# A change to a kernel

A Trainium2 kernel in Tile. Each change is traced through the code before it is run; then its result is given, and at the end why.

## The inputs

From the reference program:

~~~python
D_MODEL = 2048
BATCH = 1
SEQ = 256
DEPTH = 1
HEAD_DIM = 128
N_HEADS_DSA = 8
N_HEADS_MOBA = 8
KV_LATENT = 256
IDX_HEADS = 16
IDX_DIM = 64
DSA_TOPK_MAX = 256
MOBA_BLOCK = 256
MOBA_TOPK_MAX = 3
N_MEM = 256
N_HEADS_MEM = 4
D_FF = -(-8 * D_MODEL // (3 * 256)) * 256
ATTN_Q_BLOCK = 128
MOBA_Q_BLOCK = 64
DSA_WIDTH = N_HEADS_DSA * HEAD_DIM
MOBA_WIDTH = N_HEADS_MOBA * HEAD_DIM
MEM_WIDTH = N_HEADS_MEM * HEAD_DIM
SPLIT_SIZES = (DSA_WIDTH, KV_LATENT, IDX_HEADS * IDX_DIM, IDX_DIM, IDX_HEADS,
               MOBA_WIDTH, MOBA_WIDTH, MOBA_WIDTH, D_MODEL, D_MODEL)
IN_WIDTH = sum(SPLIT_SIZES)
ALPHA = (2.0 * DEPTH) ** 0.25
BETA = (8.0 * DEPTH) ** -0.25
LN_EPS = 1e-5
kernel_name = 'hybrid_dsa_moba_gated_deepnorm'
_drawn_inputs = setup_inputs
def setup_inputs(seed: int = 0) -> dict:
    key = jax.random.key(seed)
    ks = jax.random.split(key, 20)
    f32 = jnp.float32
    def nrm(k, shape, scale):
        return jax.random.normal(k, shape, f32) * scale
    v_off = sum(SPLIT_SIZES[:7])
    col_scale = jnp.ones((IN_WIDTH,), f32).at[v_off:v_off + MOBA_WIDTH].set(BETA)
    kv_scale = jnp.ones((2 * MEM_WIDTH,), f32).at[MEM_WIDTH:].set(BETA)
    return {
        'x': nrm(ks[0], (BATCH, SEQ, D_MODEL), 1.0),
        'mem': nrm(ks[1], (BATCH, N_MEM, D_MODEL), 1.0),
        'w_in': nrm(ks[2], (DEPTH, D_MODEL, IN_WIDTH), D_MODEL ** -0.5) * col_scale,
        'b_gate': nrm(ks[3], (DEPTH, 2, D_MODEL), 0.02),
        'kv_norm_g': 1.0 + nrm(ks[4], (DEPTH, KV_LATENT), 0.02),
        'idx_k_norm_g': 1.0 + nrm(ks[5], (DEPTH, IDX_DIM), 0.02),
        'idx_k_norm_b': nrm(ks[6], (DEPTH, IDX_DIM), 0.02),
        'w_uk': nrm(ks[7], (DEPTH, N_HEADS_DSA, HEAD_DIM, KV_LATENT), HEAD_DIM ** -0.5),
        'w_uv': nrm(ks[8], (DEPTH, N_HEADS_DSA, KV_LATENT, HEAD_DIM), BETA * KV_LATENT ** -0.5),
        'w_o_dsa': nrm(ks[9], (DEPTH, DSA_WIDTH, D_MODEL), BETA * DSA_WIDTH ** -0.5),
        'w_o_moba': nrm(ks[10], (DEPTH, MOBA_WIDTH, D_MODEL), BETA * MOBA_WIDTH ** -0.5),
        'w_out': nrm(ks[11], (DEPTH, D_MODEL, D_MODEL), BETA * D_MODEL ** -0.5),
        'w_q_mem': nrm(ks[12], (DEPTH, D_MODEL, MEM_WIDTH), D_MODEL ** -0.5),
        'w_kv_mem': nrm(ks[13], (DEPTH, D_MODEL, 2 * MEM_WIDTH), D_MODEL ** -0.5) * kv_scale,
        'w_o_mem': nrm(ks[14], (DEPTH, MEM_WIDTH, D_MODEL), BETA * MEM_WIDTH ** -0.5),
        'w_ffn_in': nrm(ks[15], (DEPTH, D_MODEL, 2 * D_FF), BETA * D_MODEL ** -0.5),
        'w_ffn_out': nrm(ks[16], (DEPTH, D_FF, D_MODEL), BETA * D_FF ** -0.5),
        'ln_g': 1.0 + nrm(ks[17], (DEPTH, 3, D_MODEL), 0.02),
        'ln_b': nrm(ks[18], (DEPTH, 3, D_MODEL), 0.02),
    }
def setup_inputs(seed=0):
    import zlib
    import numpy as np
    out = dict(_drawn_inputs(seed))
    spreads = {}
    factors = {'b_gate': 8.0, 'kv_norm_g': 8.0, 'idx_k_norm_g': 8.0, 'idx_k_norm_b': 8.0}
    for name, (base, spread) in spreads.items():
        noise = np.random.default_rng([zlib.crc32(name.encode()), seed]).standard_normal(out[name].shape)
        drawn = base * np.exp(spread * noise) if base else spread * noise
        out[name] = __import__('jax').numpy.asarray(drawn.astype(out[name].dtype))
    for name, factor in factors.items():
        out[name] = (out[name] * factor).astype(out[name].dtype)
    return out
~~~

## The kernel

This version passes the check below.

~~~python
from contextlib import ExitStack, nullcontext
import numpy as np
import concourse.bass as bass
import concourse.tile as tile
from concourse import mybir
from concourse._compat import with_exitstack
from concourse.masks import make_identity
F32 = mybir.dt.float32
F32R = mybir.dt.float32r
AF = mybir.ActivationFunctionType
ALU = mybir.AluOpType
AX = mybir.AxisListType
P = 128
S = 256
NT = S // P
D = 2048
ND = D // P
HD = 128
NH = 8
LAT = 256
IH = 16
IDIM = 64
TOPK = min(256, S // 4)
NMH = 4
DFF = 5632
C_QD, C_KV, C_QI = 0, 1024, 1280
C_KI, C_QM, C_KM, C_VM = 2304, 2384, 3408, 4432
C_GA, C_GB = 5456, 7504
ALPHA = float(2.0 ** 0.25)
EPS = 1e-5
SCALE = float(HD ** -0.5)
BIG = 1e30
TAKEN = -3e38
KC = 2
NTURN = 2
W = 512
class Side:
    def __init__(self):
        self.queue = []
    def add(self, gen):
        self.queue.append(gen)
    def step(self, n=1):
        while n > 0 and self.queue:
            try:
                next(self.queue[0])
                n -= 1
            except StopIteration:
                self.queue.pop(0)
    def finish(self):
        while self.queue:
            self.step(1)
@with_exitstack
def trunk(ctx: ExitStack, tc: tile.TileContext, a, out: bass.AP):
    nc = tc.nc
    const = ctx.enter_context(tc.tile_pool(name="const", bufs=1))
    big = ctx.enter_context(tc.tile_pool(name="big", bufs=14))
    stream = ctx.enter_context(tc.tile_pool(name="stream", bufs=3))
    work = ctx.enter_context(tc.tile_pool(name="work", bufs=2))
    acc = ctx.enter_context(tc.tile_pool(name="acc", bufs=4, space=bass.MemoryType.PSUM))
    aux = ctx.enter_context(tc.tile_pool(name="aux", bufs=4, space=bass.MemoryType.PSUM))
    dram = ctx.enter_context(tc.tile_pool(name="dram", bufs=6, space=bass.MemoryType.DRAM))
    side = Side()
    last = [None]
    lows = []
    later = []
    def flush():
        for g in list(later):
            try:
                next(g)
            except StopIteration:
                later.remove(g)
    count = [0]
    def nm(s):
        count[0] += 1
        return f"{s}_{count[0]}"
    def b8(dtype=F32R):
        return big.tile([P, D], dtype, tag="b8", name=nm("b8"))
    def ps_aux(dtype=F32):
        return aux.tile([P, W], dtype, tag="aux", name=nm("aux"))
    def ps_acc():
        return acc.tile([P, W], F32, tag="acc", name=nm("acc"))
    def stage(dtype=F32):
        return work.tile([P, W], dtype, tag="stage", name=nm("stage"), bufs=4)
    def f(ap):
        return ap.bitcast(F32)
    class Quad:
        def __init__(self, k=4, t=256):
            self.t = b8()
            self.mixed = False
            self.hi = self.t[:, :1024].rearrange("p (k t) -> p k t", k=k)
            self.lo = self.t[:, 1024:].rearrange("p (k t) -> p k t", k=k)
    def split(hi, lo, src, eng=None):
        nc.scalar.activation(hi, src, AF.Copy)
        return (eng or nc.vector).tensor_tensor(lo, src, f(hi), op=ALU.subtract)
    def behind():
        return tc.issue_after(lows[-1].ins) if lows else nullcontext()
    ident = const.tile([P, P], F32, name="ident")
    make_identity(nc, ident)
    identr = const.tile([P, P], F32R, name="identr")
    nc.vector.tensor_copy(identr, ident)
    mhalf = const.tile([P, 1], F32, name="mhalf")
    nc.gpsimd.memset(mhalf, -0.5)
    dist, dsel = [], []
    for tt in range(NT):
        k = P * (tt + 1)
        di = const.tile([P, k], F32, name=f"dist{tt}")
        nc.gpsimd.iota(di, pattern=[[-1, k]], base=tt * P, channel_multiplier=1,
                       allow_small_or_imprecise_dtypes=True)
        nc.gpsimd.affine_select(out=di, in_=di, pattern=[[-1, k]], compare_op=ALU.is_ge, fill=BIG,
                                base=tt * P, channel_multiplier=1)
        dist.append(di)
        dsel.append(const.tile([P, k], F32, name=f"dsel{tt}"))
    def row_of(src, n, name):
        t = const.tile([P, n], F32, name=name)
        nc.sync.dma_start(t, src.partition_broadcast(P))
        return t
    def bias_chunk(src):
        t = work.tile([P, W], F32, tag="bias", name=nm("bias"), bufs=3)
        nc.sync.dma_start(t, src.partition_broadcast(P))
        return t
    def rstd(dst, var, scale):
        nc.gpsimd.tensor_scalar(dst, var, scale, EPS, op0=ALU.mult, op1=ALU.add)
        nc.gpsimd.tensor_tensor(dst, dst, mhalf, op=ALU.pow)
    def to_quad(q, tt, src):
        p = ps_aux()
        for i in range(4):
            nc.tensor.transpose(p[:, i * P:(i + 1) * P], src[:, i * P:(i + 1) * P], ident)
        sl = slice(tt * P, (tt + 1) * P)
        pv = p.rearrange("p (k t) -> p k t", k=4)
        split(q.hi[:, :, sl], q.lo[:, :, sl], pv)
    def later_quad(q, tt, src):
        to_quad(q, tt, src)
        yield
    def turn(q, src, mixed=True):
        q.mixed = mixed
        yield from turned(q.hi, q.lo, src, mixed)
    def turned(hi, lo, src, mixed):
        n = src.shape[0]
        t = work.tile([P, S // 32, P], F32, tag="turn", name=nm("turn"), bufs=NTURN)[:, :n // 32]
        for i in range(4):
            nc.sync.dma_start(t[32 * i:32 * i + 32], src[:, i * P:(i + 1) * P].rearrange("(t i) c -> i t c", i=32))
        yield
        tr = work.tile([P, 4, S], F32, tag="tr", name=nm("tr"))[:, :, :n]
        v = t.rearrange("p t (j k) -> p k t j", k=4) if mixed else t.rearrange("p t (k j) -> p k t j", k=4)
        with behind():
            for i in range(4):
                nc.vector.transpose(tr[:, i, :], v[:, i])
        nc.scalar.activation(hi, tr, AF.Copy)
        yield
        nc.vector.tensor_tensor(lo, tr, f(hi), op=ALU.subtract)
    def spill():
        return dram.tile([S, W], F32, tag="spill", name=nm("spill"))
    def keep(d, tt, src):
        nc.sync.dma_start(d[tt * P:(tt + 1) * P, :], src)
    def chunk_in(pieces, c, n, held=False, mixed=False, fine=None, eng=None):
        raw = stream.tile([P, KC, W], F32, tag="raw", name=nm("raw"), bufs=5)
        at = 0
        for w in pieces:
            m = w.shape[1]
            if mixed:
                g = c * KC // 4
                rows = w[g * W:(g + 1) * W, :].rearrange("(p k) n -> p k n", k=4)[:, c * KC % 4:c * KC % 4 + KC, :]
            else:
                rows = w[c * KC * P:(c + 1) * KC * P, :].rearrange("(k p) n -> p k n", p=P)
            for k in ([slice(i, i + 1) for i in range(KC)] if fine else [slice(0, KC)]):
                last[0] = nc.sync.dma_start(raw[:, k, at:at + m], rows[:, k, :])
                if fine:
                    next(fine, None)
            at += m
        t = b8() if held else stream.tile([P, D], F32R, tag="hl", name=nm("hl"), bufs=4)
        hi, lo = [t[:, i * KC * W:(i + 1) * KC * W].rearrange("p (k n) -> p k n", k=KC) for i in range(2)]
        for k in ([slice(i, i + 1) for i in range(KC)] if fine else [slice(0, KC)]):
            ins = split(hi[:, k, :n], lo[:, k, :n], raw[:, k, :n], eng)
            if eng is None:
                lows.append(ins)
        return hi, lo
    def chunk_mm(o, act, tt, c, kts, n, w):
        hi, lo = w
        sl = slice(tt * P, (tt + 1) * P)
        for kk in range(KC):
            k = c * KC + kk
            q = act[k // 4]
            xh, xl = q.hi[:, k % 4, sl], q.lo[:, k % 4, sl]
            nc.tensor.matmul(o[:, :n], xh, hi[:, kk, :n], start=k == 0, stop=False)
            nc.tensor.matmul(o[:, :n], xh, lo[:, kk, :n], start=False, stop=False)
            nc.tensor.matmul(o[:, :n], xl, hi[:, kk, :n], start=False, stop=k == kts - 1)
    def product(act, pieces, steps=1, before=None, first=None, seq=0, stream_seq=0, done=None):
        n = sum(w.shape[1] for w in pieces)
        kts = pieces[0].shape[0] // P
        nchunk = kts // KC
        out = [ps_acc() for _ in range(NT)]
        for c in range(nchunk - seq):
            w = chunk_in(pieces, c, n, mixed=act[c * KC // 4].mixed, fine=first if c == 0 else None)
            if first is not None and c == 0:
                for _ in first:
                    pass
            if before is not None:
                before(c)
            for tt in range(NT):
                chunk_mm(out[tt], act, tt, c, kts, n, w)
            flush()
            side.step(steps)
        if seq:
            ws = []
            for i, c in enumerate(range(nchunk - seq, nchunk)):
                ws.append(chunk_in(pieces, c, n, held=i >= stream_seq, mixed=act[c * KC // 4].mixed))
                chunk_mm(out[0], act, 0, c, kts, n, ws[-1])
                side.step(steps)
            done(0, out[0])
            for i, c in enumerate(range(nchunk - seq, nchunk)):
                chunk_mm(out[1], act, 1, c, kts, n, ws[i])
                side.step(steps)
            done(1, out[1])
        elif done is not None:
            for tt in range(NT):
                done(tt, out[tt])
        return out
    def mm3(o, lh, ll, rh, rl, start, stop):
        nc.tensor.matmul(o, lh, rh, start=start, stop=False)
        nc.tensor.matmul(o, lh, rl, start=False, stop=False)
        nc.tensor.matmul(o, ll, rh, start=False, stop=stop)
    x, mem = a["x"][0], a["mem"][0]
    w_in = a["w_in"][0]
    xT = [Quad() for _ in range(4)]
    raw0 = stream.tile([P, NT, W], F32, tag="raw", name=nm("raw"), bufs=5)
    nc.sync.dma_start(raw0[:, 0, :], x[:P, :W])
    turns = {}
    def load_x(c, i):
        if c == 0 and i == 0:
            nc.sync.dma_start(raw0[:, 1, :], x[P:2 * P, :W])
            to_quad(xT[0], 0, raw0[:, 0, :])
        elif c == 0:
            to_quad(xT[0], 1, raw0[:, 1, :])
        if c in (1, 4, 7):
            j = (c + 2) // 3
            turns[j] = turn(xT[j], x[:, j * W:(j + 1) * W])
            next(turns[j])
        if c in (3, 6, 9):
            for _ in turns[c // 3]:
                pass
    ukT, uv = [], []
    def latent_weights():
        raw = b8(F32)
        rows = a["w_uk"][0].rearrange("h d c -> (h d) c")
        for i in range(4):
            nc.sync.dma_start(raw[32 * i:32 * i + 32].rearrange("p (t c) -> p t c", c=LAT // 4),
                              rows[:, i * LAT // 4:(i + 1) * LAT // 4].rearrange("(t i) c -> i t c", i=32))
        rawv = b8(F32)
        for cc in range(2):
            nc.sync.dma_start(rawv[:, cc * 1024:(cc + 1) * 1024].rearrange("p (h d) -> p h d", h=NH),
                              a["w_uv"][0].rearrange("h (c k) d -> k c h d", k=2)[cc])
        for _ in range(8):
            yield
        for cc in range(2):
            q = b8()
            tr = work.tile([P, 4, S], F32, tag="tr", name=nm("tr")).rearrange("p k t -> p (k t)")
            v = raw.rearrange("p (t j k) -> p k t j", k=2, j=32)[:, cc]
            with behind():
                for g in range(4):
                    nc.vector.transpose(tr[:, g * S:(g + 1) * S], v[:, g * 8:(g + 1) * 8])
            nc.scalar.activation(q[:, :1024], tr, AF.Copy)
            yield
            with behind():
                nc.vector.tensor_tensor(q[:, 1024:], tr, f(q[:, :1024]), op=ALU.subtract)
            ukT.append(q)
            yield
        for cc in range(2):
            q = b8()
            with behind():
                split(q[:, :1024], q[:, 1024:], rawv[:, cc * 1024:(cc + 1) * 1024])
            uv.append(q)
            yield
    def wide(wsrc, load, tail=2):
        out = [[ps_acc() for _ in range(NT)] for _ in range(2)]
        def mm(g, c, hi, lo):
            x_ = xT[c // 4]
            for tt in range(NT):
                sl = slice(tt * P, (tt + 1) * P)
                mm3(out[g][tt], x_.hi[:, c % 4, sl], x_.lo[:, c % 4, sl], hi[:, g * W:(g + 1) * W],
                    lo[:, g * W:(g + 1) * W], c == 0, c == ND - 1)
        held = []
        for c in range(ND):
            raw = stream.tile([P, 2 * W], F32, tag="raw", name=nm("raw"), bufs=5)
            t = stream.tile([P, D], F32R, tag="hl", name=nm("hl"), bufs=4)
            hi, lo = t[:, :2 * W], t[:, 2 * W:]
            parts = [slice(0, W), slice(W, 2 * W)] if c == 0 else [slice(0, 2 * W)]
            if c and c % 4 == 0:
                xT[c // 4].mixed = True
            for i, cs in enumerate(parts):
                rows = wsrc[c * P:(c + 1) * P, cs]
                if xT[c // 4].mixed:
                    rows = wsrc[c // 4 * W:(c // 4 + 1) * W, cs].rearrange("(p k) n -> p k n", k=4)[:, c % 4, :]
                last[0] = nc.sync.dma_start(raw[:, cs], rows)
                load(c, i)
            for cs in parts:
                lows.append(split(hi[:, cs], lo[:, cs], raw[:, cs]))
            if c < ND - tail:
                for g in range(2):
                    mm(g, c, hi, lo)
            else:
                held.append((c, hi, lo))
        for g in range(2):
            for h in held:
                mm(g, *h)
            yield out[g]
    qi = []
    for ps in wide(w_in[:, C_QI:C_KI], load_x):
        t = b8().rearrange("p (h t) -> p h t", h=8)
        for tt in range(NT):
            sl = slice(tt * P, (tt + 1) * P)
            qs = work.tile([P, 8, 2, IDIM], F32R, tag="tr", name=nm("tr"))
            pv = ps[tt].rearrange("p (h d) -> p h d", h=8)
            split(qs[:, :, 0, :], qs[:, :, 1, :], pv)
            for i in range(2):
                p = ps_aux(F32R)
                for j in range(4):
                    nc.tensor.transpose(p[:, j * P:(j + 1) * P],
                                        qs[:, i * 4 + j, :, :].rearrange("p a b -> p (a b)"), identr)
                pt = f(p).rearrange("p (h t) -> p h t", h=4)
                nc.scalar.activation(t[:, i * 4:i * 4 + 4, sl], pt, AF.Copy)
        qi.append(t)
    side.add(latent_weights())
    kvg = row_of(a["kv_norm_g"][0], LAT, "kvg")
    kig = row_of(a["idx_k_norm_g"][0], IDIM, "kig")
    kib = row_of(a["idx_k_norm_b"][0], IDIM, "kib")
    widx = const.tile([P, NT, IH], F32, name="widx")
    ckv = [stage()[:, :LAT] for _ in range(NT)]
    ckT = const.tile([P, 2, 2, S], F32R, name="ckT")
    kiA = const.tile([P, S], F32R, name="kiA")
    kiB = const.tile([P, S], F32R, name="kiB")
    ps = product(xT, [w_in[:, C_KV:C_QI], w_in[:, C_KI:C_QM]])
    for tt in range(NT):
        sl = slice(tt * P, (tt + 1) * P)
        p = ps[tt]
        junk = stage()
        ssq = work.tile([P, 1], F32, tag="ssq", name=nm("ssq"))
        nc.scalar.activation(junk[:, :LAT], p[:, :LAT], AF.Square, accum_out=ssq)
        r = work.tile([P, 1], F32, tag="rst", name=nm("rst"))
        rstd(r, ssq, 1.0 / LAT)
        nc.vector.scalar_tensor_tensor(ckv[tt], p[:, :LAT], r, kvg, op0=ALU.mult, op1=ALU.mult)
        st = work.tile([P, 6], F32, tag="st1", name=nm("st1"))
        mv = work.tile([P, 2], F32, tag="mv1", name=nm("mv1"))
        nc.vector.bn_stats(st, p[:, LAT:LAT + IDIM])
        nc.vector.bn_aggr(mv, st)
        r2 = work.tile([P, 1], F32, tag="rst2", name=nm("rst2"))
        rstd(r2, mv[:, 1:2], 1.0)
        kn = work.tile([P, IDIM], F32, tag="kn", name=nm("kn"))
        nc.vector.tensor_scalar(kn, p[:, LAT:LAT + IDIM], mv[:, 0:1], r2, op0=ALU.subtract, op1=ALU.mult)
        nc.vector.tensor_tensor(kn, kn, kig, op=ALU.mult)
        nc.vector.tensor_tensor(kn, kn, kib, op=ALU.add)
        nc.scalar.activation(widx[:, tt, :], p[:, LAT + IDIM:LAT + IDIM + IH], AF.Copy, scale=float(IH ** -0.5))
        ks = work.tile([P, 2, 2, IDIM], F32R, tag="ks", name=nm("ks"), bufs=1)
        nc.vector.tensor_copy(ks[:, 0, 0, :], kn)
        nc.vector.tensor_tensor(ks[:, 0, 1, :], kn, f(ks[:, 0, 0, :]), op=ALU.subtract)
        nc.vector.tensor_copy(ks[:, 1, 1, :], f(ks[:, 0, 0, :]))
        nc.vector.tensor_copy(ks[:, 1, 0, :], f(ks[:, 0, 1, :]))
        pk = ps_aux(F32R)
        for i in range(2):
            nc.tensor.transpose(pk[:, i * P:(i + 1) * P], ks[:, i, :, :].rearrange("p a b -> p (a b)"), identr)
        nc.vector.tensor_copy(kiA[:, sl], f(pk[:, 0:P]))
        nc.vector.tensor_copy(kiB[:, sl], f(pk[:, P:2 * P]))
        pc = ps_aux()
        for cc in range(2):
            nc.tensor.transpose(pc[:, cc * P:(cc + 1) * P], ckv[tt].rearrange("p (c k) -> p k c", k=2)[:, cc], ident)
        split(ckT[:, 0, :, sl], ckT[:, 1, :, sl], pc[:, :2 * P].rearrange("p (c t) -> p c t", c=2))
    khT, vh = [], []
    def latent_heads():
        for g in range(2):
            q = Quad()
            for i in range(2):
                p = ps_aux()
                for j in range(2):
                    h = g * 4 + i * 2 + j
                    for cc in range(2):
                        w = ukT[cc]
                        mm3(p[:, j * S:(j + 1) * S], w[:, h * P:(h + 1) * P], w[:, 1024 + h * P:1024 + (h + 1) * P],
                            ckT[:, 0, cc, :], ckT[:, 1, cc, :], cc == 0, cc == 1)
                pv = p.rearrange("p (k t) -> p k t", k=2)
                split(q.hi[:, 2 * i:2 * i + 2, :], q.lo[:, 2 * i:2 * i + 2, :], pv)
                yield
            khT.append(q)
        for g in range(2):
            q = Quad(k=2)
            for kt in range(NT):
                sl = slice(kt * P, (kt + 1) * P)
                p = ps_aux()
                for cc in range(2):
                    w = uv[cc]
                    mm3(p, ckT[:, 0, cc, sl], ckT[:, 1, cc, sl], w[:, g * W:(g + 1) * W],
                        w[:, 1024 + g * W:1024 + (g + 1) * W], cc == 0, cc == 1)
                split(q.hi[:, kt, :], q.lo[:, kt, :], p)
                yield
            vh.append(q)
    side.add(latent_heads())
    def heads(act, col, wsrc, steps=1, near=False):
        ps = product(act, [wsrc[:, col:col + W]], steps)
        q = Quad()
        d = None if near else spill()
        for tt in range(NT):
            s = stage()
            if near:
                nc.scalar.activation(s, ps[tt], AF.Copy)
                later.append(later_quad(q, tt, s))
            else:
                nc.scalar.activation(s.rearrange("p (a h j) -> p a h j", a=4, h=4),
                                     ps[tt].rearrange("p (h a j) -> p a h j", a=4, h=4), AF.Copy)
                keep(d, tt, s)
        if not near:
            later.append(turn(q, d, False))
        return q
    def attention(q, kT, v, bias, slopes, oT, causal):
        width = 384 if causal else 512
        PT = [b8()[:, :4 * width].rearrange("p (h t) -> p h t", h=4) for _ in range(2)]
        ss = []
        for tt in range(NT):
            sl = slice(tt * P, (tt + 1) * P)
            nk = P * (tt + 1) if causal else S
            per = W // nk
            s = work.tile([P, 4, S], F32, tag="s", name=nm("s"))[:, :, :nk]
            mx = work.tile([P, 4], F32, tag="mx", name=nm("mx"), bufs=4)
            sm = work.tile([P, 4], F32, tag="sm", name=nm("sm"), bufs=4)
            ss.append((s, mx, sm, nk))
            for b in range(4 // per):
                p = ps_aux()
                for j in range(per):
                    h = b * per + j
                    mm3(p[:, j * nk:(j + 1) * nk], q.hi[:, h, sl], q.lo[:, h, sl],
                        kT.hi[:, h, :nk], kT.lo[:, h, :nk], True, True)
                if bias is not None:
                    for j in range(per):
                        h = b * per + j
                        nc.vector.scalar_tensor_tensor(s[:, h, :], bias[tt], -slopes[h] / SCALE,
                                                       p[:, j * nk:(j + 1) * nk], op0=ALU.mult, op1=ALU.add)
                else:
                    nc.scalar.activation(s[:, b * per:(b + 1) * per, :],
                                         p.rearrange("p (h k) -> p h k", h=per), AF.Copy)
                yield
        for s, mx, sm, nk in ss:
            nc.vector.tensor_reduce(mx, s, axis=AX.X, op=ALU.max)
            nc.gpsimd.tensor_scalar(mx, mx, -SCALE, None, op0=ALU.mult)
        yield
        for s, mx, sm, nk in ss:
            for h in range(4):
                nc.scalar.activation(s[:, h, :], s[:, h, :], AF.Exp, bias=mx[:, h:h + 1], scale=SCALE,
                                     accum_out=sm[:, h:h + 1])
            nc.vector.reciprocal(sm, sm)
            yield
            if not causal:
                for h in range(4):
                    nc.vector.tensor_scalar(s[:, h, :], s[:, h, :], sm[:, h:h + 1], None, op0=ALU.mult)
        if causal:
            ds = [spill() for _ in range(NT)]
            for tt, (s, mx, sm, nk) in enumerate(ss):
                for kt in range(nk // P):
                    st = stage()
                    for h in range(4):
                        nc.vector.tensor_scalar(st.rearrange("p (a h j) -> p h a j", a=4, h=4)[:, h],
                                                s[:, h, kt * P:(kt + 1) * P].rearrange("p (a j) -> p a j", a=4),
                                                sm[:, h:h + 1], None, op0=ALU.mult)
                    keep(ds[kt], tt, st)
                    yield
            yield
            yield
            for kt in range(NT):
                sl = slice(kt * S, kt * S + S - kt * P)
                yield from turned(PT[0][:, :, sl], PT[1][:, :, sl], ds[kt][kt * P:], False)
                yield
        else:
            yield
            yield
        for tt, (s, mx, sm, nk) in enumerate([] if causal else ss):
            nkt = nk // P
            for b in range(nkt):
                p = ps_aux()
                hs = 4 // nkt
                for j in range(hs):
                    for kt in range(nkt):
                        o = (j * nkt + kt) * P
                        nc.tensor.transpose(p[:, o:o + P], s[:, b * hs + j, kt * P:(kt + 1) * P], ident)
                for kt in range(nkt):
                    pv = p.rearrange("p (h k t) -> p h k t", h=hs, k=nkt)[:, :, kt, :]
                    dst = [x[:, b * hs:(b + 1) * hs, kt * S + tt * P:kt * S + (tt + 1) * P] for x in PT]
                    split(dst[0], dst[1], pv)
                yield
        if causal:
            v = v[0]
            for b in range(2):
                p = ps_aux()
                for j in range(2):
                    h = b * 2 + j
                    o = p[:, j * S:(j + 1) * S]
                    hs = slice(h * HD, (h + 1) * HD)
                    mm3(o, v.hi[:, 0, hs], v.lo[:, 0, hs], PT[0][:, h, 0:S], PT[1][:, h, 0:S], True, False)
                    mm3(o[:, P:], v.hi[:, 1, hs], v.lo[:, 1, hs], PT[0][:, h, S:], PT[1][:, h, S:], False, True)
                split(oT.hi[:, 2 * b:2 * b + 2, :], oT.lo[:, 2 * b:2 * b + 2, :],
                      p.rearrange("p (h t) -> p h t", h=2))
                yield
            return
        ps = [ps_aux() for _ in range(4)]
        for kt in range(NT):
            while len(v) <= kt:
                yield
            ts = slice(kt * S, (kt + 1) * S)
            for h in range(4):
                hs = slice(h * HD, (h + 1) * HD)
                mm3(ps[h][:, :S], v[kt].hi[:, kt, hs], v[kt].lo[:, kt, hs], PT[0][:, h, ts], PT[1][:, h, ts],
                    kt == 0, kt == 1)
            yield
        for h in range(4):
            split(oT.hi[:, h, :], oT.lo[:, h, :], ps[h][:, :S])
    SLOPES = [2.0 ** (-8.0 * (i + 1) / NH) for i in range(NH)]
    qd = [None, None]
    oTa = [None, None]
    def dsa():
        for tt in range(NT):
            nk = P * (tt + 1)
            per = W // nk
            sl = slice(tt * P, (tt + 1) * P)
            sc = work.tile([P, S], F32, tag="score", name=nm("score"), bufs=1)[:, :nk]
            for b in range(IH // per):
                p = ps_aux()
                for j in range(per):
                    h = b * per + j
                    lhsT = qi[h // 8][:, h % 8, sl]
                    o = p[:, j * nk:(j + 1) * nk]
                    nc.tensor.matmul(o, lhsT, kiA[:, :nk], start=True, stop=False)
                    nc.tensor.matmul(o, lhsT, kiB[:, :nk], start=False, stop=True)
                r = stage()
                nc.scalar.activation(r, p, AF.Relu, scale=float(IDIM ** -0.5))
                for j in range(per):
                    h = b * per + j
                    w = widx[:, tt, h:h + 1]
                    rj = r[:, j * nk:(j + 1) * nk]
                    if h == 0:
                        nc.vector.tensor_scalar(sc, rj, w, None, op0=ALU.mult)
                    else:
                        nc.vector.scalar_tensor_tensor(sc, rj, w, sc, op0=ALU.mult, op1=ALU.add)
                yield
            nc.gpsimd.affine_select(out=sc, in_=sc, pattern=[[-1, nk]], compare_op=ALU.is_ge, fill=-BIG,
                                    base=tt * P, channel_multiplier=1)
            m8 = work.tile([P, 8], F32, tag="m8", name=nm("m8"))
            for _ in range(TOPK // 8):
                nc.vector.max(m8, sc)
                nc.vector.match_replace(sc, m8, sc, TAKEN)
                yield
            nc.vector.tensor_scalar(sc, sc, -2e38, BIG, op0=ALU.is_gt, op1=ALU.mult)
            nc.vector.tensor_tensor(dsel[tt], sc, dist[tt], op=ALU.max)
            yield
        for g in range(2):
            oTa[g] = Quad()
            yield from attention(qd[g], khT[g], [vh[g]], dsel, SLOPES[4 * g:4 * g + 4], oTa[g], True)
    for g in range(2):
        qd[g] = heads(xT, C_QD + g * W, w_in)
    side.finish()
    side.add(dsa())
    ma = [b8(F32) for _ in range(NT)]
    for j in range(4):
        bias = bias_chunk(a["b_gate"][0][0, j * W:(j + 1) * W])
        ps = product(xT, [w_in[:, C_GA + j * W:C_GA + (j + 1) * W]], 2)
        for tt in range(NT):
            nc.vector.tensor_tensor(ma[tt][:, j * W:(j + 1) * W], ps[tt], bias, op=ALU.add)
    oTb = [None, None]
    def moba(g, q, k, v):
        oTb[g] = Quad()
        yield from attention(q, k, [v], dist, SLOPES[4 * g:4 * g + 4], oTb[g], True)
    def values(act, col, wsrc, steps=1):
        ps = product(act, [wsrc[:, col:col + W]], steps)
        q = Quad(k=2)
        for tt in range(NT):
            split(q.hi[:, tt, :], q.lo[:, tt, :], ps[tt])
        return q
    for g in range(2):
        qm = heads(xT, C_QM + g * W, w_in, 2)
        km = heads(xT, C_KM + g * W, w_in, 2)
        vm = values(xT, C_VM + g * W, w_in, 2)
        side.add(moba(g, qm, km, vm))
        if g == 0:
            pass
    while oTa[1] is None or any(gen.__name__ == "dsa" for gen in side.queue):
        side.step(1)
    for tt in range(NT):
        nc.scalar.activation(ma[tt], ma[tt], AF.Sigmoid)
    for j in range(4):
        cs = slice(j * W, (j + 1) * W)
        ps = product(oTa, [a["w_o_dsa"][0][:, cs]], 2)
        for tt in range(NT):
            nc.vector.tensor_tensor(ma[tt][:, cs], ma[tt][:, cs], ps[tt], op=ALU.mult)
    mT = []
    for j in range(4):
        cs = slice(j * W, (j + 1) * W)
        bias = bias_chunk(a["b_gate"][0][1, cs])
        pg = product(xT, [w_in[:, C_GB + j * W:C_GB + (j + 1) * W]], 2)
        gb = []
        for tt in range(NT):
            g = stage()
            nc.vector.tensor_tensor(g, pg[tt], bias, op=ALU.add)
            gb.append(g)
        side.finish()
        for g in gb:
            nc.scalar.activation(g, g, AF.Sigmoid)
        ps = product(oTb, [a["w_o_moba"][0][:, cs]], 2)
        q = Quad()
        d = spill()
        for tt in range(NT):
            g = gb[tt]
            nc.vector.tensor_tensor(g, g, ps[tt], op=ALU.mult)
            nc.vector.tensor_tensor(g, g, ma[tt][:, cs], op=ALU.add)
            keep(d, tt, g)
        later.append(turn(q, d))
        q.mixed = True
        mT.append(q)
    tok = []
    def load_row(dst, src):
        for i in range(2):
            cs = slice(i * D // 2, (i + 1) * D // 2)
            with tc.issue_after(last[0].ins):
                nc.sync.dma_start(dst[:, cs], src[:, cs])
            yield
            yield
    def load_tok():
        for tt in range(NT):
            tok.append(b8(F32))
            yield from load_row(tok[tt], x[tt * P:(tt + 1) * P, :])
    class Norm:
        def __init__(self, i):
            self.i = i
            self.rows = []
            self.stats = [work.tile([P, 4, 6], F32, tag="lnst", name=nm("lnst")) for _ in range(NT)]
            self.quads = None
        def load(self):
            for src in (a["ln_g"], a["ln_b"]):
                self.rows.append(b8(F32))
                yield from load_row(self.rows[-1], src[0][self.i].partition_broadcast(P))
        def add(self, tt, j, p):
            cs = slice(j * W, (j + 1) * W)
            nc.vector.scalar_tensor_tensor(tok[tt][:, cs], tok[tt][:, cs], ALPHA, p, op0=ALU.mult, op1=ALU.add)
            nc.vector.bn_stats(self.stats[tt][:, j, :], tok[tt][:, cs])
        def scales(self, tt):
            mv = work.tile([P, 2], F32, tag="lnmv", name=nm("lnmv"))
            nc.vector.bn_aggr(mv, self.stats[tt])
            r = work.tile([P, 1], F32, tag="lnr", name=nm("lnr"))
            rstd(r, mv[:, 1:2], 1.0)
            return mv[:, 0:1], r
        def blocks(self, todo, sc):
            prev = None
            def op(tt, j, scalar, row, op0, op1):
                nonlocal prev
                t = tok[tt][:, j * W:(j + 1) * W]
                with tc.issue_after(prev.ins) if prev is not None else nullcontext():
                    prev = nc.vector.scalar_tensor_tensor(t, t, scalar, self.rows[row][:, j * W:(j + 1) * W],
                                                          op0=op0, op1=op1)
            for i in range(len(todo) + 2):
                if i >= 2:
                    tt, j = todo[i - 2]
                    op(tt, j, sc[tt][1], 1, ALU.mult, ALU.add)
                if i < len(todo):
                    tt, j = todo[i]
                    op(tt, j, sc[tt][0], 0, ALU.subtract, ALU.mult)
                if i >= 2:
                    yield todo[i - 2]
        def run(self, tts, lag):
            if self.quads is None:
                self.quads = [Quad() for _ in range(4)]
            sc = {tt: self.scales(tt) for tt in tts}
            done = []
            for tt, j in self.blocks([(tt, j) for j in range(4) for tt in tts], sc):
                done.append((tt, j))
                if len(done) > lag:
                    tt, j = done[-1 - lag]
                    to_quad(self.quads[j], tt, tok[tt][:, j * W:(j + 1) * W])
                yield
            for tt, j in done[-lag:]:
                to_quad(self.quads[j], tt, tok[tt][:, j * W:(j + 1) * W])
                yield
        def finish(self, tt):
            sc = {tt: self.scales(tt)}
            for tt, j in self.blocks([(tt, j) for j in range(4)], sc):
                cs = slice(j * W, (j + 1) * W)
                nc.sync.dma_start(out[0, tt * P:(tt + 1) * P, cs], tok[tt][:, cs])
    mem_quads = []
    def load_mem():
        for j in range(4):
            q = Quad()
            with tc.issue_after(last[0].ins):
                g = turn(q, mem[:, j * W:(j + 1) * W])
                next(g)
            mem_quads.append(q)
            yield
            for _ in g:
                yield
            yield
    n1 = Norm(0)
    side.add(load_tok())
    side.add(n1.load())
    for j in range(4):
        cs = slice(j * W, (j + 1) * W)
        ps = product(mT, [a["w_out"][0][:, cs]])
        for tt in range(NT):
            n1.add(tt, j, ps[tt])
        if j == 1:
            side.add(load_mem())
    side.finish()
    w_kv = a["w_kv_mem"][0]
    side.add(n1.run(range(NT), 4))
    side.step(2)
    kc = heads(mem_quads, 0, w_kv, 2)
    side.finish()
    x1T = n1.quads
    n2 = Norm(1)
    side.add(n2.load())
    qc = heads(x1T, 0, a["w_q_mem"][0], near=True)
    oTc = Quad()
    vcs = []
    side.add(attention(qc, kc, vcs, None, None, oTc, False))
    vc = Quad(k=2)
    def add_values(tt, p):
        split(vc.hi[:, tt, :], vc.lo[:, tt, :], p)
        vcs.append(vc)
    product(mem_quads, [w_kv[:, NMH * HD:]], 2, seq=2, stream_seq=2, done=add_values)
    wo = a["w_o_mem"][0]
    ws = {}
    def wo_chunk(j, c):
        if (j, c) not in ws:
            ws[j, c] = chunk_in([wo[:, j * W:(j + 1) * W]], c, W, held=True)
        return ws[j, c]
    for i in range(2):
        wo_chunk(i // 2, i % 2)
    side.finish()
    for tt in range(NT):
        for j in range(4):
            p = ps_acc()
            kts = NMH * HD // P
            for c in range(kts // KC):
                chunk_mm(p, [oTc], tt, c, kts, W, wo_chunk(j, c))
            n2.add(tt, j, p)
            side.step(2)
        side.finish()
        side.add(n2.run([tt], 4))
        side.step(1)
    x2T = n2.quads
    hT = []
    wf = a["w_ffn_in"][0]
    for j in range(DFF // W):
        gs = []
        def gate(tt, p):
            g = stage()
            nc.scalar.activation(g, p, AF.Silu)
            gs.append(g)
        if j == 0:
            product(x2T, [wf[:, j * W:(j + 1) * W]], seq=8, stream_seq=3, done=gate)
            side.finish()
        else:
            product(x2T, [wf[:, j * W:(j + 1) * W]], done=gate)
        pu = product(x2T, [wf[:, DFF + j * W:DFF + (j + 1) * W]])
        q = Quad()
        d = spill()
        for tt in range(NT):
            nc.vector.tensor_tensor(gs[tt], gs[tt], pu[tt], op=ALU.mult)
            keep(d, tt, gs[tt])
        later.append(turn(q, d))
        q.mixed = True
        hT.append(q)
    n3 = Norm(2)
    side.add(n3.load())
    for j in range(4):
        def finish(tt, p):
            n3.add(tt, j, p)
            if j == 3:
                n3.finish(tt)
        product(hT, [a["w_ffn_out"][0][:, j * W:(j + 1) * W]], seq=8 if j == 3 else 0, stream_seq=3, done=finish)
_INS = ["x", "mem", "w_in", "b_gate", "kv_norm_g", "idx_k_norm_g", "idx_k_norm_b", "w_uk", "w_uv", "w_o_dsa",
        "w_o_moba", "w_out", "w_q_mem", "w_kv_mem", "w_o_mem", "w_ffn_in", "w_ffn_out", "ln_g", "ln_b"]
def program(shapes):
    import concourse.bacc as bacc
    nc = bacc.Bacc("TRN2", target_bir_lowering=False, num_devices=1, dynamic_dma_scratch_size=2048)
    a = {n: nc.dram_tensor(f"in_{n}", s, F32, kind="ExternalInput").ap() for n, s in shapes.items()}
    out = nc.dram_tensor("out_0", (1, S, D), F32, kind="ExternalOutput").ap()
    with tile.TileContext(nc, schedule_with_timeline_sim=True) as tc:
        trunk(tc, a, out)
    return nc
def kernel(**inputs):
    from concourse.bass_utils import run_bass_kernel_spmd
    arrays = {n: np.ascontiguousarray(inputs[n]) for n in _INS}
    nc = program({n: v.shape for n, v in arrays.items()})
    r = run_bass_kernel_spmd(nc, [{f"in_{n}": v for n, v in arrays.items()}], core_ids=[0])
    return r.results[0]["out_0"]
~~~

## The check

Each version is built for the chip and then run in the instruction-level simulator with its race detector on. The run must end, and the outputs must be finite and agree with the reference within bounds. A version can fail by a data race, a semaphore race, a deadlock, NaN or inf, wrong values, a read of memory that it has not written, or a refusal by the build. The simulator fills memory that was never written with NaN and refuses most reads of bytes that still belong to an earlier tile. Tile gives a tile its slot at its first write; tiles of one tag take their slots in the order in which the code first writes them, while other ready work may be reordered; a deadlock over slots is found when the kernel is built.

## Change 1, to the kernel above

~~~diff
--- before.py
+++ after.py
@@ -738,25 +738,125 @@
         side.add(n2.run([tt], 4))
         side.step(1)
     x2T = n2.quads
+    FAST = (0, 1)
+    ORDER = (0, 2, 3, 1, 4, 5, 6, 7)
+    def fast_acts():
+        q = Quad()
+        for t, c in enumerate(FAST):
+            st = stage()
+            a11, a12 = [tok[0][:, (2 * c + i) * P:(2 * c + i + 1) * P] for i in range(2)]
+            a21, a22 = [tok[1][:, (2 * c + i) * P:(2 * c + i + 1) * P] for i in range(2)]
+            s1, s2, s3, s4 = [st[:, i * P:(i + 1) * P] for i in range(4)]
+            nc.vector.tensor_tensor(s1, a21, a22, op=ALU.add)
+            nc.vector.tensor_tensor(s2, s1, a11, op=ALU.subtract)
+            nc.vector.tensor_tensor(s3, a11, a21, op=ALU.subtract)
+            nc.vector.tensor_tensor(s4, a12, s2, op=ALU.subtract)
+            to_quad(q, t, st)
+        return q
+    class Banks:
+        def __init__(self, last_cell):
+            self.t, self.begun = {}, set()
+            self.last_cell = last_cell
+        def mm(self, name, x, w, stop=False):
+            if name not in self.t:
+                self.t[name] = ps_acc() if name[0] == "x" else ps_aux()
+            (xh, xl), (wh, wl) = x, w
+            mm3(self.t[name], xh, xl, wh, wl, name not in self.begun, stop)
+            self.begun.add(name)
+    def load_chunk(w, c, mixed=False):
+        raw = stream.tile([P, KC, W], F32, tag="raw", name=nm("raw"), bufs=5)
+        last[0] = nc.sync.dma_start(raw, w[c * KC * P:(c + 1) * KC * P, :].rearrange("(k p) n -> p k n", p=P))
+        return raw
+    def hl_tile():
+        t = stream.tile([P, D], F32R, tag="hl", name=nm("hl"), bufs=4)
+        return [t[:, i * KC * W:(i + 1) * KC * W].rearrange("p (k n) -> p k n", k=KC) for i in range(2)]
+    def act_of(q, k, tt):
+        sl = slice(tt * P, (tt + 1) * P)
+        return q.hi[:, k, sl], q.lo[:, k, sl]
+    def fast_cell(bk, act, sq, t, c, ws, stop):
+        q, k = act[c * KC // 4], c * KC % 4
+        a11, a12, a22 = act_of(q, k, 0), act_of(q, k + 1, 0), act_of(q, k + 1, 1)
+        s1, s2, s3, s4 = [act_of(sq, i, t) for i in range(4)]
+        r0, r1 = [load_chunk(w, c) for w in ws]
+        ha, la = hl_tile()
+        lows.append(split(ha, la, r0))
+        hb, lb = hl_tile()
+        tb = work.tile([P, 2, W], F32, tag="tw", name=nm("tw"), bufs=1)
+        nc.vector.tensor_tensor(tb[:, 0], r1[:, 0], r0[:, 0], op=ALU.subtract)
+        nc.vector.tensor_tensor(tb[:, 1], r1[:, 1], r1[:, 0], op=ALU.subtract)
+        hc, lc = hl_tile()
+        tcs = work.tile([P, 2, W], F32, tag="s", name=nm("s"))
+        nc.vector.tensor_tensor(tcs[:, 0], r1[:, 1], tb[:, 0], op=ALU.subtract)
+        nc.vector.tensor_tensor(tcs[:, 1], r0[:, 1], tcs[:, 0], op=ALU.subtract)
+        b22 = work.tile([P, 2, W], F32R, tag="s", name=nm("s"))
+        split(b22[:, 0], b22[:, 1], r1[:, 1])
+        split(hb, lb, tb)
+        lows.append(split(hc, lc, tcs))
+        bk.mm("m1", a11, (ha[:, 0], la[:, 0]), stop)
+        bk.mm("m5", s1, (hb[:, 0], lb[:, 0]), stop)
+        bk.mm("m7", s3, (hb[:, 1], lb[:, 1]), stop)
+        bk.mm("m6", s2, (hc[:, 0], lc[:, 0]), stop)
+        bk.mm("x11", a12, (ha[:, 1], la[:, 1]))
+        bk.mm("x12", s4, (b22[:, 0], b22[:, 1]))
+        bk.mm("x21", a22, (hc[:, 1], lc[:, 1]))
+    def plain_cell(bk, act, c, ws, stop):
+        q, k = act[c * KC // 4], c * KC % 4
+        for n, w in enumerate(ws):
+            raw = load_chunk(w, c)
+            hi, lo = hl_tile()
+            lows.append(split(hi, lo, raw))
+            for tt in range(NT):
+                for kk in range(KC):
+                    bk.mm(f"x{tt + 1}{n + 1}", act_of(q, k + kk, tt), (hi[:, kk], lo[:, kk]), stop and kk == KC - 1)
+            flush()
+            side.step(1)
+    def sums(bk):
+        m = bk.t
+        c11, c12, c21, c22 = [stage() for _ in range(4)]
+        nc.scalar.activation(c11, m["m1"], AF.Copy)
+        nc.vector.tensor_tensor(c12, c11, m["m6"], op=ALU.add)
+        nc.vector.tensor_tensor(c21, c12, m["m7"], op=ALU.add)
+        nc.vector.tensor_tensor(c12, c12, m["m5"], op=ALU.add)
+        nc.vector.tensor_tensor(c22, c21, m["m5"], op=ALU.add)
+        return c11, c12, c21, c22
     hT = []
     wf = a["w_ffn_in"][0]
+    sq = None
     for j in range(DFF // W):
         gs = []
         def gate(tt, p):
             g = stage()
             nc.scalar.activation(g, p, AF.Silu)
             gs.append(g)
+        q = Quad()
+        d = spill()
         if j == 0:
             product(x2T, [wf[:, j * W:(j + 1) * W]], seq=8, stream_seq=3, done=gate)
             side.finish()
+            sq = fast_acts()
+            pu = product(x2T, [wf[:, DFF + j * W:DFF + (j + 1) * W]])
+            for tt in range(NT):
+                nc.vector.tensor_tensor(gs[tt], gs[tt], pu[tt], op=ALU.mult)
+                keep(d, tt, gs[tt])
         else:
-            product(x2T, [wf[:, j * W:(j + 1) * W]], done=gate)
-        pu = product(x2T, [wf[:, DFF + j * W:DFF + (j + 1) * W]])
-        q = Quad()
-        d = spill()
-        for tt in range(NT):
-            nc.vector.tensor_tensor(gs[tt], gs[tt], pu[tt], op=ALU.mult)
-            keep(d, tt, gs[tt])
+            ws = [wf[:, j * W:(j + 1) * W], wf[:, DFF + j * W:DFF + (j + 1) * W]]
+            bk = Banks(None)
+            for i, c in enumerate(ORDER):
+                if c in FAST:
+                    fast_cell(bk, x2T, sq, FAST.index(c), c, ws, c == FAST[-1])
+                    flush()
+                    side.step(1)
+                    if c == FAST[-1]:
+                        cs = sums(bk)
+                else:
+                    plain_cell(bk, x2T, c, ws, i == len(ORDER) - 1)
+            for tt in range(NT):
+                g, u = cs[2 * tt:2 * tt + 2]
+                nc.vector.tensor_tensor(g, g, bk.t[f"x{tt + 1}1"], op=ALU.add)
+                nc.scalar.activation(g, g, AF.Silu)
+                nc.vector.tensor_tensor(u, u, bk.t[f"x{tt + 1}2"], op=ALU.add)
+                nc.vector.tensor_tensor(g, g, u, op=ALU.mult)
+                keep(d, tt, g)
         later.append(turn(q, d))
         q.mixed = True
         hT.append(q)
~~~

### Trace

1. The diff in order.
 - `fast_acts`: one new `b8` Quad `sq`, two `stage` tiles, two aux banks through `to_quad`.
 - `Banks`: four acc tiles (names starting with x) and four aux tiles (names starting with m), with start flags kept in `begun`.
 - `load_chunk` and `hl_tile`: tags `raw` (5) and `hl` (4).
 - `fast_cell`: new tag `tw` (1), and tag `s` (2) reused for `tcs` and `b22`.
 - `plain_cell` and `sums`: `hl`, and four `stage` tiles.
 - FFN loop: `q`, `d` made earlier; j=0 keeps the two products; j=1..10 use cells in `ORDER`.

2. Algebra. Let a11, a12 be row tile 0 at k-tiles 2c, 2c+1, and a21, a22 row tile 1. Let b11=r0[:,0], b21=r0[:,1], b12=r1[:,0], b22=r1[:,1]. The activations give s1=a21+a22, s2=s1-a11, s3=a11-a21, s4=a12-s2. The weights give tb0=b12-b11, tb1=b22-b12, tcs0=b22-tb0, tcs1=b21-tcs0. Is c21's sign right? Winograd subtracts a22·(t2-b21); the code adds a22·(b21-t2), which is equal. `sums` gives m1, m1+m6+m5, m1+m6+m7, m1+m6+m7+m5; with x11=a12·b21 and x12=s4·b22 these are the four outputs.

3. Indices. `fast_acts` takes `tok[.][:, (2*c+i)*P...]` for c=0,1: columns 0..511. `to_quad(q, t, st)` puts s1..s4 at k=0..3, token columns of t; `act_of(sq, i, t)` reads exactly these. For c=1, `k = c*KC%4` is 2, so k-tiles 2,3 of x2T[0]. x2T comes from `to_quad`, so `mixed` is false and the plain row layout of `load_chunk` matches. For c=7, q=act[3], k=2: k-tiles 14,15. All eight chunks occur once in `ORDER`.

4. Is tok final when `fast_acts` reads it? `side.finish()` precedes it, so `n2.run([1])` has emitted every normalization; the next writer is `n3.add`, later. Tile's RAW and WAR dependencies order both.

5. Accumulation. Each bank tile is [128,512] fp32, 2 KiB, one bank, so no group shares it. The first `mm` on a name sends start on its first matmul only. m tiles stop at c==1, fourth place in `ORDER`, after c=0. x tiles stop at i=7 with kk=1, for both n and both tt. x22 starts in the first plain cell (c=2). The rule of `first_mm` on the group's first matmul in the Trainium skill's PSUM page is met.

6. PSUM slots. acc: x11, x12, x21, x22 use 4 of 4. aux: m1, m5, m7, m6 use 4 of 4. Could another aux request wait behind these? The side queue is empty after `side.finish()`, and `turn` uses VectorE transposes, without PSUM. The m banks drain in `sums`, whose inputs are complete; the x banks drain in the tail. Next j waits only on those.

7. Operand legality. `sums` copies m1 to SBUF first, then each add has one PSUM input; the tail adds do too. Reads of PSUM come from VectorE and ScalarE alone. `b22` is F32R and both halves are written by `split` before x12. hb, hc are written by `split` before m5, m7, m6, x21. Slices start at partition 0, so no quadrants differ.

8. `hl` slots. One fast cell first-writes ha, hb, hc in that order: 3 of 4. For a following tile needing ha's slot, ha's last reader is x11, which needs only earlier-written tiles. The `s` tag: tcs then b22, two slots; the next tcs waits for ScalarE and VectorE reads, the next b22 for x12. `tw` has one slot, read by `split(hb, lb, tb)` before the next cell. `raw`: r0, r1 are 2 of 5. No ring forms.

9. `stage`, 4 slots. j=0: gate's two g plus two st make 4, and st goes after its transposes. j=1: `sums` takes all four, held to the tail; no other stage request occurs between. At j=2 the four `sums` tiles together wait for the `keep` DMAs and the multiplies, which need nothing from j=2.

10. `b8`, 14 slots: does sq cause a deadlock? In j≥1 tok 2, x2T 4, sq 1 leave 7: hT[0..6]. hT[7]'s first write, emitted in j=8, must wait. In the old code 6 were taken, hT[0..7] filled 14, and hT[8] waited likewise while j=9 and 10 went on, being other ready work. Now hT[7] and hT[8] hold both `tr` slots; hT[9] holds a `turn` slot freed by the transposes. None of this is needed by the j=10 cells, whose weights use hl, raw, s, tw. After j=10, x2T and sq release 5: hT[7..10] and the first ln row make 14.

11. End of FFN: the second row and five held chunks need 6 slots. The last product passes c=0..13 for both row tiles first, releasing hT[0..6], 7 slots. This suffices, as in the old count.

12. `flush` pacing: j≥1 has 2+12=14 calls, more than a turn's three steps. hT[10] is emitted by flushes in the first output product, before chunk 20 reads it. NoSync edges from `behind()` point to earlier low parts only, so no backward edge.

13. Space per partition, bytes. const: 512+512+32+1536+1536+1024+256+256+128+4096+1024+1024 = 11936. big 14·8192=114688. stream 20480+32768=53248. work before: bias 6144, stage 8192, turn 8192, tr 8192, s 8192, score 1024, ks 1024, kn 512, small tiles about 960: 42432. Sum 222304; with tw 4096, 226400. Capacity 229376 less the 2048 scratch is 227328. It fits by 928 bytes, unless the builder reserves more than the printed lines show.

14. Numerics: combinations are formed in fp32, then split hi/lo with three matmuls per product, as elsewhere; one Winograd level over a quarter of K adds little rounding. Intermediates stay finite.

15. Weighing: no certain fault found. The riskiest new use is sq's `b8` slot, closed by the independence of the j=8..10 weight path from hT[7] and by sq and x2T releasing five slots. Next is the SBUF total, closed at 928 bytes spare. The forecast is that the check is passed.

Verdict before the run: it passes the check (chance of passing: 83 in 100).

### Result

The version passed the check. It also gave the right result on a Trainium2 chip.

## Why change 1 passed

A near version deadlocked:

~~~text
DeadlockException: Deadlock detected!
Tile b8_1302_8458 (needed by I-8868, InstActivation from kernel.py::148) is waiting for a slot of tag 'b8' of pool 'big' (bufs=14); all of that tag's slots are held by b8_1022_6803, b8_1078_7134, b8_1134_7465, b8_1190_7796, b8_1246_8127, b8_689_4608, b8_699_4686, b8_901_6015, b8_902_6016, b8_903_6017, b8_904_6018, b8_917_6129, b8_943_6305, b8_966_6472.
Tile raw_1460_9356 (needed by I-9357, InstDMACopy from kernel.py::768) is waiting for a slot of tag 'raw' of pool 'stream' (bufs=5); all of that tag's slots are held by raw_1442_9253, raw_1443_9255, raw_1454_9305, raw_1456_9322, raw_1458_9339.
[cut]
~~~

From that version to this one:

~~~diff
--- before.py
+++ after.py
@@ -782,5 +782,5 @@
         lows.append(split(ha, la, r0))
         hb, lb = hl_tile()
-        tb = work.tile([P, 2, W], F32, tag="tr", name=nm("tr"))
+        tb = work.tile([P, 2, W], F32, tag="tw", name=nm("tw"), bufs=1)
         nc.vector.tensor_tensor(tb[:, 0], r1[:, 0], r0[:, 0], op=ALU.subtract)
         nc.vector.tensor_tensor(tb[:, 1], r1[:, 1], r1[:, 0], op=ALU.subtract)
~~~

The place most likely to break is the FFN loop from j=8 on. There `tok` holds 2 slots of `b8`, `x2T` 4, `sq` 1 and hT[0..6] 7, which makes all 14. The `turn` of hT[7] has already written its `tr` tile, but its `nc.scalar.activation(hi, tr, AF.Copy)` must wait for a `b8` slot, and hT[8] stops the same way. Both slots of `tr` are then held until `x2T` and `sq` are released, which only the remaining cells can bring about.

The line that keeps it right is `tb = work.tile([P, 2, W], F32, tag="tw", name=nm("tw"), bufs=1)`: the cells need no `tr` slot.

In the near version `tb` asked for `tr`, so the cells waited for the parked turns and the turns for the cells. Its message fits: `b8_1302_8458`, needed by an InstActivation, is likely hT[7], and 14 holders are named. The `raw` tile waiting behind five held ones is likely the weight loads backed up behind the stopped cell. The printed part shows no `tr` entry, as the message is cut. The deciding rule, a slot at first write in code order within a tag, is given with the check; the counts come from the code.

The trace in hindsight. The forecast was right. Step 10 decided it: it found hT[7] waiting for `b8`, said that hT[7] and hT[8] "hold both `tr` slots", and showed that the later cells' weights use `hl`, `raw`, `s` and `tw`. The near version's 14 holders match its count, 2+4+1+7. The recounts agree: 14 flushes for j≥1, chunks c=0..13 releasing hT[0..6], 6 further slots for the second row and held chunks, 226400 bytes against 227328. Step 13 left open whether the builder reserves more than is printed; the successful build settles that the version fits, though not the exact margin. The result also settles the numerics of step 14, on the simulator and on the chip.

To carry over. When new code in a loop borrows an existing tag, check whether a deferred helper can sit on all of that tag's slots while it waits for a slot of another pool, and whether the borrowing code is what must run to free that other slot.
